# A change to a kernel

A Trainium2 kernel in raw Bass. Each change is traced through the code before it is run; then its result is given, and at the end why.

## The inputs

From the reference program:

~~~python
D_MODEL = 1024
BATCH = 1
SEQ = 512
DEPTH = 1
N_HEADS = 8
N_KV_HEADS = 2
HEAD_DIM = 64
Q_PER_KV = N_HEADS // N_KV_HEADS
ROT_DIM = HEAD_DIM // 4
ROPE_THETA = 500000.0
CMP_LEN = 32
CMP_STRIDE = 16
CMP_HIDDEN = 256
SLC_LEN = 64
SLC_TOPK = 16
WINDOW = 512
Q_BLOCK = 128
ATTN_WIDTH = N_HEADS * HEAD_DIM
KV_WIDTH = N_KV_HEADS * HEAD_DIM
SSM_WIDTH = 512
SSM_GROUP = 16
SSM_GROUPS = SSM_WIDTH // SSM_GROUP
SSM_STATE = 64
SSM_CHUNK = 128
D_FF = 2816
CONV_WIDTH = 3
EPS = 1e-6
NEG_INF = -1e30
FORCE_SCORE = 1e4
IN_SIZES = (ATTN_WIDTH, KV_WIDTH, KV_WIDTH, KV_WIDTH, KV_WIDTH, KV_WIDTH, KV_WIDTH,
            3 * N_HEADS, SSM_WIDTH, D_MODEL, D_MODEL)
IN_OFFSETS = tuple(int(v) for v in np.cumsum(IN_SIZES)[:-1])
D_IN = int(sum(IN_SIZES))
kernel_name = "hybrid_nsa_s5_convffn_block"
~~~

The reference program's inputs, by name, type and shape:

~~~text
x: float32 [1, 512, 1024]
positions: int32 [1, 512]
norm_mix: float32 [1, 1024]
w_in: float32 [1, 1024, 3864]
cmp_k_pe: float32 [1, 32, 64]
cmp_k_w1: float32 [1, 2048, 256]
cmp_k_w2: float32 [1, 256, 64]
cmp_v_pe: float32 [1, 32, 64]
cmp_v_w1: float32 [1, 2048, 256]
cmp_v_w2: float32 [1, 256, 64]
ssm_a_re: float32 [1, 32, 64]
ssm_a_im: float32 [1, 32, 64]
ssm_b_re: float32 [1, 32, 64, 16]
ssm_b_im: float32 [1, 32, 64, 16]
ssm_c_re: float32 [1, 32, 16, 64]
ssm_c_im: float32 [1, 32, 16, 64]
ssm_d: float32 [1, 512]
ssm_log_dt: float32 [1, 32]
ssm_w_glu: float32 [1, 512, 512]
w_proj_a: float32 [1, 512, 1024]
w_proj_b: float32 [1, 512, 1024]
w_out: float32 [1, 1024, 1024]
norm_ffn: float32 [1, 1024]
w_up: float32 [1, 1024, 5632]
conv_w: float32 [1, 3, 5632]
conv_b: float32 [1, 5632]
w_down: float32 [1, 2816, 1024]
norm_final: float32 [1024]
~~~

## The kernel

This version passes the check below. Parts that the changes do not touch are left out, as marked.

~~~python
from contextlib import ExitStack
import math
import numpy as np
import concourse.bass as bass
from concourse import mybir
from concourse.alu_op_type import AluOpType as ALU
ACT = mybir.ActivationFunctionType
F32 = mybir.dt.float32
F32R = mybir.dt.float32r
BF16 = mybir.dt.bfloat16
I32 = mybir.dt.int32
AX = mybir.AxisListType.X
P = 128
T = 512
D = 1024
KT = D // P
NQT = T // P
HD = 64
NKV = 2
REP = 4
NCMP = 31
NCP = 32
# ... lines 23 to 34 left out
RING = 4
# ... lines 36 to 42 left out
U_V = 0
# ... lines 44 to 48 left out
U_Q = (14, 16, 18, 21)
# ... lines 50 to 56 left out
VN = 256 + 24
CST = {}
# ... lines 59 to 61 left out
    at = 0
# ... lines 63 to 66 left out
N_CST = _columns(CST, [("ident", P), ("perm", P), ("causal", P), ("cadd", NQT * 64), ("c01", NQT * 64),
# ... lines 68 to 73 left out
    def __init__(self, eng, sem, start=0):
        self.eng, self.sem, self.n, self.reg, self.per, self.at = eng, sem, start, None, 0, 0
# ... lines 76 to 79 left out
    def wait(self, back=0):
# ... lines 81 to 86 left out
        self.reg, self.per, self.at = reg, per, self.n
# ... lines 88 to 91 left out
def build(nc, wst, xT, cst_d, pre_d, late_d, pos_d, outT):
    with ExitStack() as ctx:
        def at(name, shape, dt, offset):
            return nc.alloc_sbuf_tensor_at(name, shape, dt, offset=offset)
        def sem(name):
            return ctx.enter_context(nc.semaphore(name))
        K = 1024
# ... lines 99 to 102 left out
        wh = at("wh", [P, RING, KT, P], F32R, B0 + 48 * K)
        wl = at("wl", [P, RING, KT, P], F32R, B0 + 64 * K)
        wf = at("wf", [P, RING, KT, P], F32, B0 + 80 * K)
        late = at("late", [P, N_LATE], F32, B0 + 96 * K)
        cst = at("cst", [P, N_CST], F32, B0 + 97 * K)
        ones = at("ones", [P, P], F32, B0 + 101 * K)
        R0 = B0 + 102 * K
        q32 = at("q32", [P, REP, T], F32, R0)
        ksh = at("ksh", [P, 2, NKV, T], F32R, R0 + 8 * K)
        ksl = at("ksl", [P, 2, NKV, T], F32R, R0 + 16 * K)
        vst = at("vst", [P, NQT, 2 * NKV, P], F32R, R0 + 24 * K)
        kch = at("kch", [P, NKV, NCP], F32R, R0 + 32 * K)
        kcl = at("kcl", [P, NKV, NCP], F32R, R0 + 32 * K + 256)
        vcs = at("vcs", [2 * NCP, NKV, P], F32R, R0 + 32 * K + 512)
        gt = at("gt", [P, NQT, 24], F32, R0 + 33 * K + 512)
        identb = at("identb", [P, P], BF16, R0 + 34 * K)
        maskb = at("maskb", [P, P], BF16, R0 + 34 * K + 256)
        R1 = R0 + 34 * K + 512
        pre = at("pre", [P, N_PRE], F32, R1)
        cosT = at("cosT", [P, T], F32, R1 + 6 * K)
        sinT = at("sinT", [P, T], F32, R1 + 8 * K)
        xr = at("xr", [P, 2, T], F32, R1 + 10 * K)
        rt = at("rt", [P, 2, T], F32, R1 + 14 * K)
# ... lines 126 to 135 stand in the diff
        bb = at("bb", [P, 2, 2, NP, GH], F32, R1 + 42 * K - 256)
        ltab = at("ltab", [P, 2, HP, TC + 1, GH], F32, R1 + 46 * K - 256)
        ttab = at("ttab", [P, 2, HP, P], F32, R1 + 55 * K - 256)
        vre = at("vre", [P, 2, HP, NC], F32, R1 + 63 * K - 256)
        uin = at("uin", [P, 2 * HP, NC], F32, R1 + 67 * K + 256)
        rtab = at("rtab", [P, 2, HP, NC], F32, R1 + 18 * K)
        w2t = at("w2t", [P, 2, HP, P], F32, B0)
        ksb = at("ksb", [GH, 2 * HP, P], F32, B0)
        mtab = at("mtab", [P, 2 * HP, P], F32, B0 + 8 * K)
        atmp = at("atmp", [P, HP * (TC + 1) * GH], F32, R1 + 63 * K - 256)
        xs = at("xs", [P, 2, 2, HP, NC], F32, R1 + 55 * K - 256)
        ysb = at("ysb", [P, 2 * HP, NC], F32, R1 + 26 * K)
        uperm = at("uperm", [P, 2, TC, NC], F32, R1 + 10 * K)
        posi = at("posi", [P, T], I32, R1 + 22 * K)
# ... lines 150 to 152 left out
        def psum(i, *dims):
            v = bank[i][:]
            if not dims:
                return v
            n = int(np.prod(dims))
            names = "abcd"[:len(dims)]
            return v[:, 0:n].rearrange(f"p ({' '.join(names)}) -> p {' '.join(names)}",
                                       **dict(zip(names, dims)))
        def c(name, rows=slice(None)):
            return cst[rows, CST[name][0]:CST[name][1]]
        def pr(name, rows=slice(None)):
            return pre[rows, PRE[name][0]:PRE[name][1]]
        def lt(name):
            return late[:, LATE[name][0]:LATE[name][1]]
        x_in = [sem(f"x_in{i}") for i in range(4)]
        pre_in, cst_in, late_in, pos_in = sem("pre_in"), sem("cst_in"), sem("late_in"), sem("pos_in")
        x_back = sem("x_back")
        w_in = [sem(f"w_in{i}") for i in range(RING)]
        w_hi, w_lo, w_used = sem("w_hi"), sem("w_lo"), sem("w_used")
        sq_ok, ss_ok = sem("sq_ok"), sem("ss_ok")
        var_ok, sd_ok = sem("var_ok"), sem("sd_ok")
        ones_ok, zero_ok = sem("ones_ok"), sem("zero_ok")
        h_ok, hh_ok, hl_ok = sem("h_ok"), sem("hh_ok"), sem("hl_ok")
        dve, act = sem("dve"), sem("act")
        ang_ok, trig_ok = sem("ang_ok"), sem("trig_ok")
        bf_ok = sem("bf_ok")
# ... lines 179 to 184 stand in the diff
        perm_ok, roped = sem("perm_ok"), sem("roped")
        kh_ok = sem("kh_ok")
        u_put = [sem(f"u_put{i}") for i in range(4)]
        u_get = sem("u_get")
        sk_ok = sem("sk_ok")
        w2_ok, tr_ok, t_ok = sem("w2_ok"), sem("tr_ok"), sem("t_ok")
        l_ok, kk_ok, kse_ok = sem("l_ok"), sem("kk_ok"), sem("kse_ok")
        m_in = sem("m_in")
        vm_ok, ve_ok, xs_ok = sem("vm_ok"), sem("ve_ok"), sem("xs_ok")
        ym_ok, ye_ok, y_put, y_in = sem("ym_ok"), sem("ye_ok"), sem("y_put"), sem("y_in")
        FEAT = [U_KC, U_VC] + [U_U + i for i in range(4)]
        FEAT += [U_KSL, U_KWN] + list(U_Q)
        place = {u: n for n, u in enumerate(FEAT)}
        rope_place = {u: n for n, u in enumerate([U_KSL, U_KWN] + list(U_Q))}
# ... lines 199 to 204 left out
        yah = at("yah", [P, REP, T], F32R, R1)
        yal = at("yal", [P, REP, T], F32R, R1 + 8 * K)
        qs = at("qs", [P, NKV, T], F32R, R1 + 16 * K)
        prob = at("prob", [P, 1280], F32, R1 + 20 * K)
        pc = at("pc", [P, NQT, NKV, NCP], F32, R1 + 31 * K)
        small = at("small", [P, 40], F32, R1 + 32 * K)
        olo = at("olo", [P, T], F32, R1 + 33 * K)
        y32 = at("y32", [P, T], F32, R1 + 35 * K)
        graw = at("graw", [P, 2 * KT, T], F32, R1 + 39 * K)
# ... lines 214 to 231 left out
        yraw = at("yraw", [P, 4, TC, NC], F32, R0)
        yg = at("yg", [P, 4, T], F32, R0 + 8 * K)
        ygh = at("ygh", [P, 4, T], F32R, R0 + 16 * K)
        ygl = at("ygl", [P, 4, T], F32R, R0 + 24 * K)
        ybh = at("ybh", [P, 4, T], F32R, R0)
        ybl = at("ybl", [P, 4, T], F32R, R1 + 16 * K)
        yb = at("yb", [P, 2, T], F32, R1 + 25 * K)
# ... lines 239 to 241 left out
        sgl = at("sgl", [P, 2, T], F32, R1 + 29 * K)
        mt = at("mt", [P, 2, 2, T], F32, R0 + 16 * K)
        mgh = at("mgh", [P, KT, T], F32R, R1 + 39 * K)
        mgl = at("mgl", [P, KT, T], F32R, R1 + 55 * K)
        sg_ok, mg_ok = sem("sg_ok"), sem("mg_ok")
        ml_ok = sem("ml_ok")
        T0 = R0 + 88 * K
        gth = at("gth", [P, UPC, T], F32R, R0)
        gtl = at("gtl", [P, UPC, T], F32R, R0 + 44 * K)
# ... lines 251 to 253 left out
        sq2 = at("sq2", [P, T], F32, R0 + 8 * K)
        acc = at("acc", [P, T], F32, R0 + 12 * K)
        acc3 = at("acc3", [P, T], F32, T0 + 4 * K)
        nt = at("nt", [P, 3, T], F32, R0 + 24 * K)
# ... lines 258 to 270 left out
        def tensor_attention_to_end(pe, ready, three):
            M = nc.tensor
# ... lines 273 to 275 left out
            pe.wait_ge(gelu_ok, 4)
# ... lines 277 to 279 left out
            with pe.Fori(0, REP, 1) as r:
                def gates_part(j, part):
# ... lines 282 to 285 left out
                    for k in range(4 * part, 4 * part + 4):
                        ins = three(psum(0), wh[:, s, k], wl[:, s, k], hh[:, k], hl[:, k], k == 0, k == KT - 1)
                    if part:
                        ins.then_inc(w_used, 1)
                def scores(i):
                    kv, b = i // 2, i % 2
                    if i == 0:
                        pe.wait_ge(q_hi, r * 2 + 2)
                        pe.wait_ge(q_lo, r * 2 + 2)
                        for t in range(NQT):
                            for kv_ in range(NKV):
                                out = psum(3)[:, 256 + 64 * t + 32 * kv_:256 + 64 * t + 32 * kv_ + 32]
                                M.matmul(out, qs[:, kv_, P * t:P * t + P], kch[:, kv_], start=True, stop=False)
                                M.matmul(out, qs[:, kv_, P * t:P * t + P], kcl[:, kv_], start=False, stop=True)
                    for tiles in BANKS:
                        for t in tiles:
# ... lines 302 to 304 left out
                            M.matmul(out, qs[:, kv, P * t:P * t + P], ksh[:, b, kv, 0:n], start=True, stop=False)
                            M.matmul(out, qs[:, kv, P * t:P * t + P], ksl[:, b, kv, 0:n], start=False, stop=False)
                            ins = M.matmul(out[:, n - P:n], identb[:], maskb[:], start=False, stop=True)
                        ins.then_inc(s_ok, 1)
                def transposes(i):
# ... lines 310 to 312 left out
                    for kt in (0, 1, 3, 2):
                        if i == 1 and kt == 2:
                            for t in range(NQT):
                                M.matmul(psum(6)[64 * (t // 2):64 * (t // 2) + 64,
                                                 256 + P * (t % 2):256 + P * (t % 2) + P],
                                         pc[:, t].rearrange("p a b -> p (a b)"), c("ident"), start=True, stop=True)
                        bk, at_ = PT_AT[kt]
                        for t in range(kt, NQT):
                            col = at_ + P * (t - kt)
                            ins = M.transpose(psum(bk)[:, col:col + P], prob[:, P_AT[t] + P * kt:P_AT[t] + P * kt + P],
                                              c("ident"))
                        if kt != 1:
                            ins.then_inc(pt_ok, 1)
                def values_product(i):
# ... lines 327 to 331 left out
                    for kt in range(NQT):
                        n = T - P * kt
                        for x_ in (pth, ptl):
                            ins = M.matmul(psum(7)[:, P * kt:T], vst[:, kt, 2 * b + kv], x_[:, PS_AT[kt]:PS_AT[kt] + n],
                                           start=(b == 0 and kt == 0 and x_ is pth), stop=False)
                    if b:
                        pe.wait_ge(pch_ok, r * 2 + 2)
                        pe.wait_ge(pcl_ok, r * 2 + 2)
                        M.matmul(psum(7), vcs[:, kv], pcth[:], start=False, stop=False)
                        M.matmul(psum(7), vcs[:, kv], pctl[:], start=False, stop=True).then_inc(o_ok, 1)
# ... lines 342 to 361 left out
            for n in range(4):
# ... lines 363 to 367 left out
                for k in range(4):
                    if n == 0:
                        pe.wait_ge(ygl_ok, k + 1)
                    ins = three(psum(n), wh[:, s, 4 * (n % 2) + k], wl[:, s, 4 * (n % 2) + k], ygh[:, k], ygl[:, k],
# ... lines 372 to 374 left out
            with pe.Fori(0, 2, 1) as b:
                for j in range(4):
# ... lines 377 to 381 left out
                    for k in range(4):
                        three(psum(4 + 2 * (j % 2)), wh[:, s, k], wl[:, s, k], yah[:, k], yal[:, k], k == 0, k == 3)
                    if j == 0:
                        pe.wait_ge(ybl_ok, 4)
                    for k in range(4):
                        ins = three(psum(5 + 2 * (j % 2)), wh[:, s, 4 + k], wl[:, s, 4 + k], ybh[:, k], ybl[:, k],
                                    k == 0, k == 3)
                    ins.then_inc(w_used, 1)
            with pe.Fori(0, 2, 1) as b:
                for j in range(4):
# ... lines 392 to 394 left out
                    for k in range(KT):
                        if j == 0:
                            pe.wait_ge(ml_ok, k + 1)
                        ins = three(psum(j % 2), wh[:, s, k], wl[:, s, k], mgh[:, k], mgl[:, k], k == 0, k == KT - 1)
# ... lines 399 to 401 left out
            M.matmul(psum(7), ones[:], acc[:], start=True, stop=True).then_inc(ss2_ok, 1)
            pe.wait_ge(glus_ok, 4)
            with pe.Fori(0, UPC // 2, 1) as b:
                for j in range(4):
# ... lines 406 to 408 left out
                    for k in range(KT):
                        if j == 0:
                            pe.wait_ge(x2l_ok, k + 1)
                        ins = three(psum(2 + j % 2), wh[:, s, k], wl[:, s, k], hh[:, k], hl[:, k], k == 0, k == KT - 1)
                    ins.then_inc(w_used, 1)
            with pe.Fori(0, 2, 1) as b:
                for o in range(4):
                    pe.wait_ge(x2_ok, b * 4 + (o + 1))
                    for m in range(3):
# ... lines 418 to 420 left out
                        for k in range(8 * m, min(8 * m + 8, UPC)):
                            if o == 0:
                                pe.wait_ge(gl_ok, k + 1)
                            ins = three(psum(o % 2), wh[:, s, k % 8], wl[:, s, k % 8], gth[:, k], gtl[:, k],
# ... lines 425 to 427 left out
            M.matmul(psum(7), ones[:], acc3[:], start=True, stop=True).then_inc(ss2_ok, 1)
        def scalar_attention_to_end(a, prep):
# ... lines 430 to 433 left out
            def prep_next(base, j, reg, per):
# ... lines 435 to 437 left out
                A.activation(wh[:, u % RING], wf[:, u % RING], ACT.Copy).then_inc(w_hi, 1)
            with a.Fori(0, REP, 1) as r:
                def exps(i):
                    for n, tiles in enumerate(BANKS):
                        a.wait_ge(mx_ok, r * 12 + (3 * i + n + 1))
                        for t in tiles:
                            bk, at_ = S_AT[t]
                            w_ = P * (t + 1)
                            A.activation(prob[:, P_AT[t]:P_AT[t] + w_], psum(bk)[:, at_:at_ + w_], ACT.Exp,
                                         bias=nmx[:, t:t + 1], scale=1.0, accum_out=sums[:, t:t + 1]).then_inc(e_ok, 1)
                def his(i):
                    for n in range(3):
                        a.wait_ge(pt_ok, r * 12 + (3 * i + n + 1))
                        if i == 1 and n == 2:
                            for half in range(2):
                                A.activation(pcth[:, 256 * half:256 * half + 256],
                                             psum(6)[64 * half:64 * half + 64, 256:512], ACT.Copy).then_inc(pch_ok, 1)
                        w_ = 256 if n == 2 else 512
                        A.activation(pth[:, 512 * n:512 * n + w_], psum(4 + n)[:, 0:w_], ACT.Copy).then_inc(pth_ok, 1)
                def gate_raw(j):
                    prep_next(U_G, j, r, 4)
                    A.activation(graw[:, bass.ds(r * 4 + j, 1), :].rearrange("p a b -> p (a b)"), psum(0),
                                 ACT.Copy).then_inc(g_ok, 1)
                def out_lo(kv):
                    a.wait_ge(o_ok, r * 2 + (kv + 1))
                    a.wait_ge(o_free, r * 2 + (kv + 1))
                    A.activation(olo[0:HD], psum(7)[HD:P], ACT.Copy).then_inc(ol_ok, 1)
                for kv in range(NKV):
                    rows = slice(64 * kv, 64 * kv + 64)
                    A.activation(qs[rows, kv, :], q32[rows, bass.ds(r, 1), :].rearrange("p a b -> p (a b)"), ACT.Copy,
# ... lines 468 to 488 left out
            for i in range(4):
                A.activation(yg[:, i].rearrange("p (c j) -> p j c", j=TC), yraw[:, i],
                             ACT.Gelu_apprx_tanh).then_inc(ygelu, 1)
                a.wait_ge(ygelu, i + 1)
                A.activation(ygh[:, i], yg[:, i], ACT.Copy).then_inc(ygh_ok, 1)
# ... lines 494 to 500 left out
            for n in range(4):
# ... lines 502 to 511 left out
                A.activation(ybh[:, n], yb[:, n % 2], ACT.Copy).then_inc(ybh_ok, 1)
# ... lines 513 to 518 left out
            with a.Fori(0, UPC // 2, 1) as b:
                for p_ in range(2):
# ... lines 521 to 525 left out
                    A.activation(gth[:, bass.ds(b * 2 + p_, 1), :].rearrange("p a b -> p (a b)"), sl[:],
                                 ACT.Copy).then_inc(gh_ok, 1)
# ... lines 528 to 532 left out
        def vector_attention_to_end(v, own, tt, ts, stt):
# ... lines 534 to 542 left out
            with v.Fori(0, REP, 1) as r:
                own.enter(r, 52)
                def maxima(i):
                    for n, tiles in enumerate(BANKS):
# ... lines 547 to 549 left out
                        for t in tiles:
                            bk, at_ = S_AT[t]
                            w_ = P * (t + 1)
                            own.inc(V.tensor_reduce(small[:, 36 + t:37 + t], psum(bk)[:, at_:at_ + w_], AX, ALU.max))
# ... lines 554 to 573 left out
                def los(i):
                    for n in range(3):
                        v.wait_ge(pth_ok, r * 12 + (3 * i + n + 1))
                        cols = slice(512 * n, 512 * n + (256 if n == 2 else 512))
                        V.tensor_tensor(ptl[:, cols], psum(4 + n)[:, 0:cols.stop - cols.start],
                                        pth[:, cols].bitcast(F32), ALU.subtract).then_inc(ptl_ok, 1)
                    if i == 1:
                        v.wait_ge(pch_ok, r * 2 + 2)
                        for half in range(2):
                            cols = slice(256 * half, 256 * half + 256)
                            V.tensor_tensor(pctl[:, cols], psum(6)[64 * half:64 * half + 64, 256:512],
                                            pcth[:, cols].bitcast(F32), ALU.subtract).then_inc(pcl_ok, 1)
# ... lines 586 to 588 left out
                def flat4(x_):
                    return x_[:].rearrange("p a b c -> p (a b c)")
                pc8 = pc[:].rearrange("p a b c -> p (a b) c")
                v.wait_ge(q_hi, r * 2 + 2)
                for kv in range(NKV):
                    rows, other = slice(64 * kv, 64 * kv + 64), slice(64 - 64 * kv, 128 - 64 * kv)
                    V.scalar_tensor_tensor(out=qs[other, kv, :], in0=flat2(q32[rows, bass.ds(r, 1), :]),
                                           scalar=HD ** -0.5, in1=qs[rows, kv, :].bitcast(F32), op0=ALU.mult,
                                           op1=ALU.subtract).then_inc(q_lo, 1)
                maxima(0)
                own.step(V.tensor_reduce(cmx, pc8, AX, ALU.max))
                V.tensor_tensor(pc8, pc8, cmx.unsqueeze(2).to_broadcast([P, 8, NCP]), ALU.subtract).then_inc(cm_ok, 1)
# ... lines 601 to 606 left out
                c4 = csum.rearrange("p (a b) -> p a b", b=NKV)
# ... lines 608 to 623 left out
                V.tensor_tensor(flat2(yal[:, bass.ds(r, 1), :]), y32[:], flat2(yah[:, bass.ds(r, 1), :]).bitcast(F32),
                                ALU.subtract).then_inc(yl_ok, 1)
            own.leave(REP)
            for i in range(4):
                v.wait_ge(ygh_ok, i + 1)
                V.tensor_tensor(ygl[:, i], yg[:, i], ygh[:, i].bitcast(F32), ALU.subtract).then_inc(ygl_ok, 1)
            for n in range(4):
# ... lines 631 to 633 left out
                V.tensor_tensor(ybl[:, n], yb[:, n % 2], ybh[:, n].bitcast(F32), ALU.subtract).then_inc(ybl_ok, 1)
            own.step(V.memset(acc[:], 0.0))
            with v.Fori(0, 2, 1) as b:
                own.enter(b, 12)
                for j in range(4):
# ... lines 639 to 648 left out
                    V.tensor_tensor(flat2(mgl[:, blk, :]), mt[:, j % 2, 0], flat2(mgh[:, blk, :]).bitcast(F32),
                                    ALU.subtract).then_inc(ml_ok, 1)
            own.leave(2)
            v.wait_ge(x_back, 16)
            with v.Fori(0, 2, 1) as b:
                own.enter(b, 12)
                for j in range(4):
# ... lines 656 to 663 left out
                    V.scalar_tensor_tensor(out=flat2(hl[:, blk, :]), in0=xb, scalar=gain,
                                           in1=flat2(hh[:, blk, :]).bitcast(F32), op0=ALU.mult,
                                           op1=ALU.subtract).then_inc(x2l_ok, 1)
# ... lines 667 to 679 left out
            with v.Fori(0, UPC // 2, 1) as b:
                own.enter(b, 10)
                def convolved(j):
                    g_ = j % 2
                    w_ = [lt("cw")[:, bass.ds(b * 12 + (3 * j + k), 1)] for k in range(3)]
# ... lines 685 to 687 left out
                    ts(cv[:, g_], raw[:, j, 2:2 + T], w_[2], ALU.mult, lt("cb")[:, bass.ds(b * 4 + j, 1)], ALU.add)
                    stt(cv[:, g_], raw[:, j, 1:1 + T], w_[1], ALU.mult, cv[:, g_], ALU.add)
                    ins = V.scalar_tensor_tensor(out=cv[:, g_], in0=raw[:, j, 0:T], scalar=w_[0], in1=cv[:, g_],
# ... lines 691 to 695 left out
                for p_ in range(2):
# ... lines 697 to 702 left out
                    V.tensor_tensor(flat2(gtl[:, blk, :]), sl[:], flat2(gth[:, blk, :]).bitcast(F32),
                                    ALU.subtract).then_inc(gl_ok, 1)
# ... lines 705 to 727 left out
            def load(u, s, back):
                if back is not None:
                    sp.wait_ge(w_lo, back)
                sp.dma_start(wf[:, s], wst[u]).then_inc(w_in[s], 16)
            for s in range(RING):
                load(s, s, None)
            with sp.Fori(1, NU // RING, 1) as b:
                for s in range(RING):
                    load(b * RING + s, s, b * RING + (s - (RING - 1)))
            for u in range(NU - NU % RING, NU):
                load(u, u % RING, u - (RING - 1))
            store_output(sp)
# ... lines 740 to 745 stand in the diff
            def split(s, hi, used):
                g.wait_ge(w_hi, hi)
                if used is not None:
                    g.wait_ge(w_used, used)
                nc.gpsimd.tensor_tensor(wl[:, s], wf[:, s], wh[:, s].bitcast(F32),
                                        ALU.subtract).then_inc(w_lo, 1)
            for s in range(RING):
                split(s, s + 1, None)
            g.wait_ge(hl_ok, KT)
            nc.gpsimd.memset(mtab[:], 0.0).then_inc(zero_ok, 1)
            with g.Fori(1, NU // RING, 1) as b:
                for s in range(RING):
# ... lines 758 to 761 left out
        def _(a):
# ... lines 763 to 765 left out
            a.dma_start(cst[:], cst_d).then_inc(cst_in, 16)
            a.dma_start(posi[:], pos_d).then_inc(pos_in, 16)
            a.dma_start(late[:], late_d).then_inc(late_in, 16)
            def prep(u):
# ... lines 770 to 772 left out
                c_hi.inc(nc.scalar.activation(wh[:, u % RING], wf[:, u % RING], ACT.Copy))
# ... lines 774 to 784 left out
            for k in range(KT):
                a.wait_ge(h_ok, k + 1)
                nc.scalar.activation(hh[:, k], x32[:, k], ACT.Copy).then_inc(hh_ok, 1)
# ... lines 788 to 790 left out
            def values():
                a.wait_ge(w_used, 3)
                for t in range(NQT):
                    nc.scalar.activation(vst[:, t, :, 0:HD], psum(2 + t)[:, 0:256].rearrange("p (c d) -> p c d", d=HD),
                                         ACT.Copy)
                    nc.scalar.activation(gt[:, t, :], psum(2 + t)[:, 256:VN], ACT.Sigmoid).then_inc(v_hi, 1)
            def stack(n):
                if n:
                    a.wait_ge(fl_ok, 1)
                for kv in range(NKV):
                    src = psum(n % 2)[64 * kv:64 * kv + 64, :]
                    nc.scalar.activation(x2[0:64, kv, :], src, ACT.Copy)
                    ins = nc.scalar.activation(x2[64:128, kv, 0:T - 1], src[:, 1:T], ACT.Copy)
# ... lines 804 to 806 left out
            def u_block(i):
                n = place[U_U + i]
                if i >= 2:
                    a.wait_ge(u_put[i - 2], 16)
                c_out.step(nc.scalar.activation(uperm[:, i % 2], psum(n % 2)[:].rearrange("p (c j) -> p j c", j=TC),
                                                ACT.Copy))
                a.dma_start(u_scr[P * i:P * i + P], uperm[:, i % 2]).then_inc(u_put[i], 16)
            def rope_block(u):
                m = rope_place[u]
                if m < 2:
                    a.wait_ge(u_put[2 + m], 16)
                else:
                    a.wait_ge(roped, m - 1)
                c_out.inc(nc.scalar.activation(xr[:, m % 2], psum(place[u] % 2), ACT.Copy))
            def flat_hi(n):
# ... lines 822 to 828 stand in the diff
                    for half in range(2):
                        ins = nc.scalar.activation(ksh[64 * half:64 * half + 64, b, kv, :],
                                                   rt[64 * kv:64 * kv + 64, 1, :], ACT.Copy)
                        ins.then_inc(kh_ok, 1)
            def u_load(hf):
                for i in range(2 * hf, 2 * hf + 2):
                    a.wait_ge(u_put[i], 16)
                if hf:
                    a.wait_ge(ym_ok, 1)
                for m in range(TC):
                    a.dma_start(uin[GH * m:GH * m + GH],
                                u_scr.rearrange("(g h) j c -> h j g c", h=GH)[:, TC - 1 - m, 16 * hf:16 * hf + 16, :]
                                ).then_inc(u_get, 16)
            def turned(n):
                a.wait_ge(tr_ok, n + 1)
                if n == 2:
                    a.wait_ge(ym_ok, 1)
                for i in range(2):
                    nc.scalar.activation(ttab[:, n % 2, 4 * i:4 * i + 4, :].rearrange("p a b -> p (a b)"),
                                         psum(3 + i), ACT.Copy).then_inc(t_ok, 1)
            def toeplitz(hf):
                a.wait_ge(kk_ok, hf + 1)
                for q in range(4):
                    nc.scalar.activation(ksb[:, 4 * q:4 * q + 4, :].rearrange("p a b -> p (a b)"),
                                         psum(5)[32 * q:32 * q + GH, :], ACT.Copy).then_inc(kse_ok, 1)
                a.wait_ge(kse_ok, 4 * hf + 4)
# ... lines 855 to 861 stand in the diff
                                ksb[:, :, 0:GH * (TC - j)]).then_inc(m_in, 16)
            def sums(hf):
                a.wait_ge(vm_ok, hf + 1)
                a.wait_ge(l_ok, hf + 1)
                for i in range(2):
                    nc.scalar.activation(vre[:, i].rearrange("p a b -> p (a b)"), psum(3 + i),
                                         ACT.Copy).then_inc(ve_ok, 1)
            def y_store(hf):
                a.wait_ge(ym_ok, hf + 1)
                if hf:
                    a.wait_ge(y_put, 16 * TC)
                else:
                    a.wait_ge(fll_ok, 2)
                for i in range(2):
                    ins = nc.scalar.activation(ysb[:, 8 * i:8 * i + 8, :].rearrange("p a b -> p (a b)"),
                                               psum(3 + i), ACT.Copy)
                    ins.then_inc(ye_ok, 1)
                a.wait_ge(ye_ok, 2 * hf + 2)
                for j in range(TC):
                    a.dma_start(y_scr.rearrange("(g h) j c -> h j g c", h=GH)[:, j, 16 * hf:16 * hf + 16, :],
# ... lines 882 to 905 stand in the diff
            after = {
                2: [values],
                3: [lambda: stack(0), lambda: flat_hi(0)],
                4: [lambda: stack(1)],
                5: [lambda: u_block(0)], 6: [lambda: u_block(1)], 7: [lambda: u_block(2), lambda: u_load(0)],
                8: [lambda: u_block(3)],
                10: [lambda: rope_block(U_KSL)],
# ... lines 913 to 919 stand in the diff
                21: [lambda: rope_block(U_Q[3]), lambda: y_store(0), lambda: u_load(1), lambda: turned(2)],
                22: [lambda: gelu(1), lambda: turned(3)],
            }
            for v in range(U_G):
                if v in after:
                    feature_done(v)
# ... lines 926 to 931 stand in the diff
            y_store(1)
            scalar_attention_to_end(a, prep)
        @block.vector
        def _(v):
            own = Count(v, dve)
            V = nc.vector
            def tt(o, x, y, op):
                own.step(V.tensor_tensor(o, x, y, op))
            def ts(o, x, s1, op1, s2=None, op2=None):
                if op2 is None:
                    own.step(V.tensor_scalar(o, x, s1, None, op1))
                else:
                    own.step(V.tensor_scalar(o, x, s1, s2, op1, op2))
# ... lines 945 to 959 left out
            ts(S["k"], S["k"], MAGIC, ALU.subtract)
# ... lines 961 to 964 left out
            ts(S["t0"], S["t0"], MAGIC, ALU.subtract)
            tt(S["t1"], S["k"], S["t0"], ALU.subtract)
# ... lines 967 to 987 left out
            def h_lo(k):
                v.wait_ge(hh_ok, k + 1)
                c_hl.inc(V.tensor_tensor(hl[:, k], x32[:, k], hh[:, k].bitcast(F32), ALU.subtract))
# ... lines 991 to 1002 left out
            ts(cosT[:], cosT[:], MAGIC, ALU.subtract)
# ... lines 1004 to 1013 left out
            own.step(V.tensor_copy(identb[:], c("ident")))
            V.tensor_copy(maskb[:], c("causal")).then_inc(bf_ok, 1)
            for t in range(NQT):
                v.wait_ge(v_hi, t + 1)
                V.tensor_tensor(vst[:, t, :, HD:P], psum(2 + t)[:, 0:256].rearrange("p (c d) -> p c d", d=HD),
                                vst[:, t, :, 0:HD].bitcast(F32), ALU.subtract).then_inc(v_lo, 1)
            def flat(n):
                v.wait_ge(out_ok, n + 1)
                if n:
                    v.wait_ge(fll_ok, 1)
                pe = pr("pev" if n else "pek").unsqueeze(2).to_broadcast([P, 16, NCMP])
                for kv in range(NKV):
                    span = x2[:, kv, :]
                    src = bass.AP(tensor=span.tensor, offset=span.offset, ap=[list(span.ap[0]), [2, 16], [16, NCMP]])
# ... lines 1028 to 1034 stand in the diff
            flat(1)
            tt(S["th"], pr("aim"), S["dt"], ALU.mult)
            ts(S["k"], S["th"], 1 / TWO_PI, ALU.mult, MAGIC, ALU.add)
            ts(S["k"], S["k"], MAGIC, ALU.subtract)
            for part in (C1, C2, C3):
                stt(S["th"], S["k"], -part, ALU.mult, S["th"], ALU.add)
            ts(S["th"], S["th"], 0.5, ALU.mult)
            tt(S["r"], S["th"], S["th"], ALU.mult)
            horner(S["s"], S["r"], [1 / math.factorial(13), -1 / math.factorial(11), f[9], -f[7], f[5], -f[3]])
            stt(S["s"], S["s"], 1.0, ALU.add, S["th"], ALU.mult)
            horner(S["co"], S["r"], [1 / math.factorial(12), -f[10], f[8], -f[6], f[4], -f[2]])
            ts(S["co"], S["co"], 1.0, ALU.add)
            stt(S["c1"], S["s"], -2.0, ALU.mult, S["s"], ALU.mult)
# ... lines 1048 to 1062 left out
            tt(S["fi"], S["fi"], S["t0"], ALU.subtract)
# ... lines 1064 to 1067 left out
            def square(zr, zi, xr_, xi):
# ... lines 1069 to 1071 left out
                tt(zr, S["t0"], S["t1"], ALU.subtract)
# ... lines 1073 to 1082 left out
            def power(lo, hi, by):
# ... lines 1084 to 1089 left out
                tt(zr, zr, prod[:, 0:n], ALU.subtract)
# ... lines 1091 to 1101 left out
            tt(bbar[:, 0], bbar[:, 0], t2, ALU.subtract)
# ... lines 1103 to 1106 left out
            for e in range(2):
                rows = slice(64 * e, 64 * e + 64)
                own.step(V.tensor_copy(bb[rows, :, e], bbar[rows]))
            def cplx(dst_r, dst_i, pr_, pi_, qr, qi, tmp, negate=False, last=own):
                tt(dst_r, pr_, qr, ALU.mult)
                tt(tmp, pi_, qi, ALU.mult)
                tt(dst_r, dst_r, tmp, ALU.subtract)
                tt(dst_i, pr_, qi, ALU.mult)
                tt(tmp, pi_, qr, ALU.mult)
                if negate:
                    last.step(V.scalar_tensor_tensor(out=dst_i, in0=dst_i, scalar=-1.0, in1=tmp, op0=ALU.mult,
                                                     op1=ALU.subtract))
                else:
                    last.step(V.tensor_tensor(dst_i, dst_i, tmp, ALU.add))
            def input_table(hf):
                pairs = slice(HP * hf, HP * hf + HP)
# ... lines 1123 to 1130 left out
            def output_table(hf):
                pairs = slice(HP * hf, HP * hf + HP)
# ... lines 1133 to 1140 left out
            def phases(hf):
                pairs = slice(HP * hf, HP * hf + HP)
                own.step(V.memset(rtab[:, 0, :, 0:1], 1.0))
                own.step(V.memset(rtab[:, 1, :, 0:1], 0.0))
                for i in range(6):
                    m = 2 ** i
                    u_ = [S[f"u{m}{x}"][:, pairs].unsqueeze(2).to_broadcast([P, HP, m]) for x in "ri"]
                    lo, hi = slice(0, m), slice(m, 2 * m)
                    cplx(rtab[:, 0, :, hi], rtab[:, 1, :, hi], rtab[:, 0, :, lo], rtab[:, 1, :, lo], u_[0], u_[1],
                         rt[:, 0].rearrange("p (a b) -> p a b", a=HP)[:, :, lo])
            def skips():
                own.step(V.memset(skip[:], 0.0))
                V.tensor_tensor(skip[0:GH], c("eye16", slice(0, GH)).unsqueeze(1).to_broadcast([GH, G, GH]),
                                pr("d", slice(0, GH)).unsqueeze(2).to_broadcast([GH, G, GH]),
                                ALU.mult).then_inc(sk_ok, 1)
            def states(hf):
# ... lines 1157 to 1165 left out
                tt(z[1], z[1], t3, ALU.subtract)
# ... lines 1167 to 1179 left out
            def rope(n, dst):
                v.wait_ge(perm_ok, n + 1)
                w = NCMP if n == ROPE_CMP else T
                src = kcs[:] if n == ROPE_CMP else xr[:, (n - (n > ROPE_CMP)) % 2]
                at_ = slice(31, None, 16) if n == ROPE_CMP else slice(None)
# ... lines 1185 to 1187 left out
            def keys_lo(b):
                v.wait_ge(kh_ok, 4 * b + 4)
                for kv in range(NKV):
                    rows, other = slice(64 * kv, 64 * kv + 64), slice(64 - 64 * kv, 128 - 64 * kv)
                    own.step(V.tensor_tensor(ksl[rows, b, kv, :], rt[rows, 1, :], ksh[rows, b, kv, :].bitcast(F32),
                                             ALU.subtract))
                    own.inc(V.tensor_copy(ksl[other, b, kv, :], ksl[rows, b, kv, :].bitcast(F32)))
                own.wait()
            def compressed_keys_lo():
                v.wait_ge(kh_ok, 12)
                for kv in range(NKV):
                    rows, other = slice(64 * kv, 64 * kv + 64), slice(64 - 64 * kv, 128 - 64 * kv)
                    own.step(V.tensor_tensor(kcl[rows, kv, 0:NCMP], rt[rows, 1, 0:NCMP],
                                             kch[rows, kv, 0:NCMP].bitcast(F32), ALU.subtract))
                    own.step(V.tensor_copy(kcl[other, kv, 0:NCMP], kcl[rows, kv, 0:NCMP].bitcast(F32)))
            def compressed_values_lo():
                v.wait_ge(cmpe_ok, 3)
                for kv in range(NKV):
                    rows = slice(NCP * kv, NCP * kv + NCMP)
                    V.tensor_tensor(vcs[rows, kv, HD:P], psum(5)[rows, 0:HD], vcs[rows, kv, 0:HD].bitcast(F32),
                                    ALU.subtract).then_inc(vc_ok, 1)
# ... lines 1209 to 1220 left out
            rope(4, rt[:, 1, 0:NCMP])
# ... lines 1222 to 1231 left out
        def _(pe):
            M = nc.tensor
            def ready(u):
                pe.wait_ge(w_lo, u + 1)
            def three(out, s_hi, s_lo, m_hi, m_lo, first, last):
                M.matmul(out, s_hi, m_hi, start=first, stop=False)
                M.matmul(out, s_hi, m_lo, start=False, stop=False)
                return M.matmul(out, s_lo, m_hi, start=False, stop=last)
            pe.wait_ge(ones_ok, 1)
            for k in range(KT):
                pe.wait_ge(sq_ok, k + 1)
                M.matmul(psum(7), ones[:], xr[:, k % 2], start=(k == 0), stop=(k == KT - 1)).then_inc(ss_ok, 1)
            for m in range(3):
                ready(U_V + m)
                for kk in range(3 if m < 2 else 2):
                    k = 3 * m + kk
                    pe.wait_ge(hl_ok, k + 1)
                    w_ = [b_[:, (U_V + m) % RING].rearrange("p a b -> p (a b)")[:, kk * VN:(kk + 1) * VN]
                          for b_ in (wh, wl)]
                    for t in range(NQT):
                        tok = slice(P * t, P * t + P)
                        ins = three(psum(2 + t)[:, 0:VN], hh[:, k, tok], hl[:, k, tok], w_[0], w_[1],
                                    k == 0, k == KT - 1)
                ins.then_inc(w_used, 1)
            def feature(u):
                n = place[u]
                ready(u)
                if n >= 2:
                    pe.wait_ge(out_ok, n - 1)
                for k in range(KT):
                    ins = three(psum(n % 2), wh[:, u % RING, k], wl[:, u % RING, k], hh[:, k], hl[:, k],
                                k == 0, k == KT - 1)
                ins.then_inc(w_used, 1)
            def compress(u, n, m):
                ready(u)
# ... lines 1267 to 1281 stand in the diff
                    pe.wait_ge(cmpe_ok, 1)
                else:
                    pe.wait_ge(kse_ok, 4)
                w2 = pr("w2v" if n else "w2k").rearrange("p (a b) -> p a b", b=HD)
                for kv in range(NKV):
                    for hc in range(2):
                        if n:
                            ins = M.matmul(psum(5)[NCP * kv:NCP * kv + NCMP, 0:HD], g32[:, hc, kv, :], w2[:, hc, :],
                                           start=(hc == 0), stop=(hc == 1))
                        else:
                            ins = M.matmul(psum(5)[64 * kv:64 * kv + 64, 0:NCMP], w2[:, hc, :], g32[:, hc, kv, :],
                                           start=(hc == 0), stop=(hc == 1))
                ins.then_inc(cmp_ok, 1)
            def partner(n):
                src = kcs[:] if n == ROPE_CMP else xr[:, (n - (n > ROPE_CMP)) % 2]
                w = NCMP if n == ROPE_CMP else T
# ... lines 1298 to 1306 left out
                M.matmul(psum(2)[:, 0:w], c("perm"), src, start=True, stop=True).then_inc(perm_ok, 1)
            def turn(n):
# ... lines 1309 to 1316 left out
                for i in range(HP):
                    ins = M.transpose(psum(3 + i // 4)[:, P * (i % 4):P * (i % 4) + P], w2t[:, n % 2, i], c("ident"))
                ins.then_inc(tr_ok, 1)
            def lag_blocks(hf):
# ... lines 1321 to 1324 left out
                for gl in range(2 * HP):
                    q, col = gl // 4, P * (gl % 4)
                    for i in range(2):
                        ins = M.matmul(psum(5)[32 * q:32 * q + GH, col:col + P],
# ... lines 1329 to 1331 left out
                    ins = M.matmul(psum(5)[32 * q:32 * q + GH, col:col + GH], c("eye16"),
                                   skip[:, 2 * HP * hf + gl, :], start=False, stop=True)
                ins.then_inc(kk_ok, 1)
            def chunk_sums(hf):
                pe.wait_ge(t_ok, 4 * hf + 4)
                pe.wait_ge(u_get, 16 * TC * (hf + 1))
                for i in range(2):
                    for gl in range(2 * HP):
                        e, hp = gl % 2, gl // 2
                        ins = M.matmul(psum(3 + i)[64 * e:64 * e + 64, NC * hp:NC * hp + NC],
                                       ttab[:, i, hp, 64 * e:64 * e + 64], uin[:, gl, :], start=True, stop=True)
                ins.then_inc(vm_ok, 1)
            def ssm_out(hf):
# ... lines 1345 to 1347 left out
                for hp in range(HP):
                    at_ = NC * (2 * hp % 8)
                    out = psum(3 + hp // 4)[:, at_:at_ + 2 * NC]
                    for i in range(2):
                        M.matmul(out, ltab[:, i, hp, 1:TC + 1, :].rearrange("p a b -> p (a b)"),
                                 xs[:, i, :, hp, :], start=(i == 0), stop=False)
                    for e in range(2):
                        ins = M.matmul(out[:, NC * e:NC * e + NC], mtab[:, 2 * hp + e, :], uin[:, 2 * hp + e, :],
                                       start=False, stop=(e == 1))
                ins.then_inc(ym_ok, 1)
            for u in [U_KC, U_VC] + [U_U + i for i in range(4)]:
                feature(u)
            compress(U_W1K[0], 0, 0)
            feature(U_KSL)
            compress(U_W1K[1], 0, 1)
            partner(0)
            feature(U_KWN)
            turn(0)
            compress(U_W1K[2], 0, 2)
            partner(1)
            feature(U_Q[0])
# ... lines 1369 to 1374 stand in the diff
            compress(U_W1V[0], 1, 0)
            compress_out(0)
            partner(3)
            feature(U_Q[2])
            compress(U_W1V[1], 1, 1)
            compress(U_W1V[2], 1, 2)
            partner(4)
            feature(U_Q[3])
            ssm_out(0)
            partner(5)
            turn(2)
# ... lines 1386 to 1391 stand in the diff
            ssm_out(1)
            tensor_attention_to_end(pe, ready, three)
def _blocks(w):
    return w.reshape(-1, P, w.shape[1]).transpose(1, 0, 2)
def _pack(i):
    g = {n: np.asarray(a) for n, a in i.items()}
    w_in = g["w_in"][0]
    off = np.cumsum([0, 512] + 6 * [128] + [24, 512, 1024, 1024])
    q0, kc0, vc0, ks0, vs0, kw0, vw0, ng0, u0, ga0, gb0 = off[:11]
    wst = np.zeros((NU, P, KT * P), np.float32)
    def put(u, a, at=0):
        a = np.asarray(a).reshape(P, -1)
        wst[u][:, at:at + a.shape[1]] = a
    wb = _blocks(w_in)
    gates = [ng0 + (kv * REP + r) * 3 + br for br in range(3) for r in range(REP) for kv in range(NKV)]
# ... lines 1407 to 1411 left out
    for r, u in enumerate(U_Q):
        cols = np.r_[[q0 + (kv * REP + r) * HD + d for kv in range(NKV) for d in range(HD)]]
# ... lines 1414 to 1424 left out
    rows = [(kv * REP + r) * HD + d for r in range(REP) for kv in range(NKV) for d in range(HD)]
    pa, pb = _blocks(g["w_proj_a"][0][rows]), _blocks(g["w_proj_b"][0])
    wo, up, dn = _blocks(g["w_out"][0]), _blocks(g["w_up"][0]), _blocks(g["w_down"][0])
    for o in range(KT):
        cols = slice(P * o, P * o + P)
# ... lines 1430 to 1437 left out
    cst = np.zeros((P, N_CST), np.float32)
    def cput(name, a):
        a = np.asarray(a, np.float32).reshape(np.shape(a)[0], -1)
        cst[:a.shape[0], CST[name][0]:CST[name][1]] = a
    cput("ident", np.eye(P))
    perm = np.zeros((P, P))
    for kv in range(NKV):
# ... lines 1445 to 1451 left out
    ok = (np.arange(NCP)[None, None, :] * 16 + 31 <= t) & (np.arange(NCP) < NCMP)
    ok = np.broadcast_to(ok[:, :, None, :], (P, NQT, NKV, NCP))
# ... lines 1454 to 1488 left out
    return {"wst": wst.reshape(NU, P, KT, P), "xT": xT, "cst": cst, "pre": pre, "late": late, "pos": pos}
_DT = {"pos": I32}
_ORDER = ("wst", "xT", "cst", "pre", "late", "pos")
# ... lines 1492 to 1504 left out
~~~

## The check

Each version is built for the chip and then run in the instruction-level simulator with its race detector on. The run must end, and the outputs must be finite and agree with the reference within bounds. A version can fail by a data race, a semaphore race, a deadlock, NaN or inf, wrong values, a read of memory that it has not written, or a refusal by the build. The simulator fills memory that was never written with NaN and refuses most reads of bytes that still belong to an earlier tile.

## Change 1, to the kernel above

~~~diff
--- before.py
+++ after.py
@@ -126,10 +126,11 @@
         skip = at("skip", [P, G, GH], F32, R1 + 22 * K)
         x2 = at("x2", [P, NKV, T], F32, R1 + 18 * K)
         fl32 = at("fl32", [P, 16, NKV, NCMP], F32, R1 + 26 * K)
-        flh = at("flh", [P, 16, NKV, NCMP], F32R, R1 + 30 * K)
-        fll = at("fll", [P, 16, NKV, NCMP], F32R, R1 + 34 * K)
+        flh = at("flh", [P, 17, NKV, NCMP], F32R, R1 + 30 * K)
+        fll = at("fll", [P, 17, NKV, NCMP], F32R, R1 + 30 * K + 4224)
+        htok = [at("htok0", [NKV * NCMP, 256], F32, R0 + 6 * K), at("htok1", [NKV * NCMP, 256], F32, R1 + 30 * K)]
         kcs = at("kcs", [P, NCMP], F32, R0 + 33 * K + 896)
-        g32 = at("g32", [P, 2, NKV, NCMP], F32, R1 + 38 * K)
+        g32 = at("g32", [P, 2, NKV, NCMP], F32, R1 + 5568)
         sm = at("sm", [P, 32, NP], F32, R1 + 38 * K + 512)
         pw = at("pw", [P, 2, TC + 1, NP], F32, R1 + 40 * K + 512)
         bbar = at("bbar", [P, 2, NP, GH], F32, R1 + 24 * K)
@@ -179,6 +180,7 @@
         v_hi, v_lo = sem("v_hi"), sem("v_lo")
         out_ok = sem("out_ok")
         fl_ok, flh_ok, fll_ok = sem("fl_ok"), sem("flh_ok"), sem("fll_ok")
+        hid_ok, hidt_ok = sem("hid_ok"), sem("hidt_ok")
         gelu_ok = sem("gelu_ok")
         vc_ok = sem("vc_ok")
         cmp_ok, cmpe_ok = sem("cmp_ok"), sem("cmpe_ok")
@@ -740,6 +742,8 @@
         @block.gpsimd
         def _(g):
             nc.gpsimd.memset(ones[:], 1.0).then_inc(ones_ok, 1)
+            for x_ in (flh, fll):
+                nc.gpsimd.memset(x_[:, 16].bitcast(F32), 0.0).then_inc(zero_ok, 1)
             nc.gpsimd.memset(kch[:].bitcast(F32), 0.0).then_inc(zero_ok, 1)
             nc.gpsimd.memset(kcl[:].bitcast(F32), 0.0).then_inc(zero_ok, 1)
             nc.gpsimd.memset(vcs[:].bitcast(F32), 0.0).then_inc(zero_ok, 1)
@@ -822,7 +826,7 @@
                 a.wait_ge(fl_ok, n + 1)
                 if n:
                     a.wait_ge(w_used, U_W1K[3] + 1)
-                nc.scalar.activation(flh[:], fl32[:], ACT.Copy).then_inc(flh_ok, 1)
+                nc.scalar.activation(flh[:, 0:16], fl32[:], ACT.Copy).then_inc(flh_ok, 1)
             def keys(b):
                 a.wait_ge(roped, b + 1)
                 for kv in range(NKV):
@@ -855,7 +859,7 @@
                 if hf:
                     a.wait_ge(ym_ok, 1)
                 else:
-                    a.wait_ge(zero_ok, 4)
+                    a.wait_ge(zero_ok, 6)
                 for m in range(TC):
                     j = TC - 1 - m
                     a.dma_start(mtab[GH * m:GH * m + GH, :, GH * j:P],
@@ -882,24 +886,27 @@
                                 ysb[GH * j:GH * j + GH]).then_inc(y_put, 16)
             def gelu(n):
                 a.wait_ge(w_used, (U_W1V if n else U_W1K)[3] + 1)
+                nc.scalar.activation(htok[n][:], psum(6)[0:NKV * NCMP, 0:256], ACT.Gelu_apprx_tanh).then_inc(hid_ok, 1)
+            def hidden(n):
+                a.wait_ge(hidt_ok, n + 1)
                 if n:
                     a.wait_ge(cmp_ok, 1)
                 for i in range(2):
-                    nc.scalar.activation(g32[:, i].rearrange("p a b -> p (a b)"), psum(6 + i)[:, 0:62],
-                                         ACT.Gelu_apprx_tanh).then_inc(gelu_ok, 1)
+                    nc.scalar.activation(g32[:, i].rearrange("p a b -> p (a b)"), psum(7)[:, 62 * i:62 * i + 62],
+                                         ACT.Copy).then_inc(gelu_ok, 1)
             def kcmp_out():
                 a.wait_ge(cmp_ok, 1)
                 nc.scalar.activation(kcs[:], psum(5)[:, 0:NCMP], ACT.Copy).then_inc(cmpe_ok, 1)
             def kcmp_hi():
                 a.wait_ge(roped, ROPE_CMP + 1)
-                a.wait_ge(zero_ok, 3)
+                a.wait_ge(zero_ok, 5)
                 for kv in range(NKV):
                     for half in range(2):
                         nc.scalar.activation(kch[64 * half:64 * half + 64, kv, 0:NCMP],
                                              rt[64 * kv:64 * kv + 64, 1, 0:NCMP], ACT.Copy).then_inc(kh_ok, 1)
             def vcmp_hi():
                 a.wait_ge(cmp_ok, 2)
-                a.wait_ge(zero_ok, 3)
+                a.wait_ge(zero_ok, 5)
                 for kv in range(NKV):
                     nc.scalar.activation(vcs[NCP * kv:NCP * kv + NCMP, kv, 0:HD],
                                          psum(5)[NCP * kv:NCP * kv + NCMP, 0:HD], ACT.Copy).then_inc(cmpe_ok, 1)
@@ -913,7 +920,7 @@
                 12: [lambda: rope_block(U_KWN), lambda: turned(0), lambda: keys(0)],
                 14: [lambda: rope_block(U_Q[0]), lambda: turned(1), lambda: keys(1)],
                 15: [lambda: gelu(0), lambda: flat_hi(1)],
-                16: [lambda: rope_block(U_Q[1])],
+                16: [lambda: rope_block(U_Q[1]), lambda: hidden(0)],
                 17: [lambda: sums(0), lambda: toeplitz(0), kcmp_out],
                 18: [lambda: rope_block(U_Q[2])],
                 20: [kcmp_hi],
@@ -926,6 +933,7 @@
                     for f in after[v]:
                         f()
                 prep(v + RING)
+            hidden(1)
             sums(1)
             vcmp_hi()
             toeplitz(1)
@@ -1028,7 +1036,7 @@
                     (c_fl if kv else own).step(V.tensor_tensor(fl32[:, :, kv, :], src, pe, ALU.add))
             def flat_lo(n):
                 v.wait_ge(flh_ok, n + 1)
-                V.tensor_tensor(fll[:], fl32[:], flh[:].bitcast(F32), ALU.subtract).then_inc(fll_ok, 1)
+                V.tensor_tensor(fll[:, 0:16], fl32[:], flh[:, 0:16].bitcast(F32), ALU.subtract).then_inc(fll_ok, 1)
             c_fl, c_w2, c_l, c_xs, c_roped = (Count(v, s_) for s_ in (fl_ok, w2_ok, l_ok, xs_ok, roped))
             flat(0)
             flat_lo(0)
@@ -1267,15 +1275,22 @@
                 if m == 0:
                     pe.wait_ge(fll_ok, n + 1)
                     if n:
-                        pe.wait_ge(gelu_ok, 2)
+                        pe.wait_ge(hid_ok, 1)
+                    else:
+                        pe.wait_ge(zero_ok, 2)
                 for i in range(4):
-                    for hc in range(2):
-                        w_ = [b_[:, u % RING].rearrange("p a b -> p (a b)")[:, 256 * i + P * hc:256 * i + P * hc + P]
-                              for b_ in (wh, wl)]
-                        x_ = [b_[:, 4 * m + i].rearrange("p a b -> p (a b)") for b_ in (flh, fll)]
-                        ins = three(psum(6 + hc)[:, 0:62], w_[0], w_[1], x_[0], x_[1], m == 0 and i == 0,
-                                    m == 3 and i == 3)
+                    w_ = [b_[:, u % RING].rearrange("p a b -> p (a b)")[:, 256 * i:256 * i + 256] for b_ in (wh, wl)]
+                    x_ = [b_[:, 4 * m + i:4 * m + i + 2].rearrange("p c a b -> p (c a b)") for b_ in (flh, fll)]
+                    ins = three(psum(6)[0:4 * NCMP, 0:256], x_[0], x_[1], w_[0], w_[1], m == 0 and i == 0,
+                                m == 3 and i == 3)
                 ins.then_inc(w_used, 1)
+            def compress_turn(n):
+                pe.wait_ge(hid_ok, n + 1)
+                rows = slice(0, NKV * NCMP)
+                for i in range(2):
+                    ins = M.matmul(psum(7)[:, 62 * i:62 * i + 62], htok[n][:, P * i:P * i + P],
+                                   cst[rows, CST["ident"][0]:CST["ident"][0] + NKV * NCMP], start=True, stop=True)
+                ins.then_inc(hidt_ok, 1)
             def compress_out(n):
                 pe.wait_ge(gelu_ok, 2 * n + 2)
                 if n:
@@ -1369,6 +1384,7 @@
             turn(1)
             compress(U_W1K[3], 0, 3)
             lag_blocks(0)
+            compress_turn(0)
             feature(U_Q[1])
             partner(2)
             chunk_sums(0)
@@ -1386,6 +1402,7 @@
             compress(U_W1V[3], 1, 3)
             turn(3)
             partner(6)
+            compress_turn(1)
             chunk_sums(1)
             compress_out(1)
             lag_blocks(1)
~~~

### Trace

1. Hunks in order.
 - Allocation: `flh` and `fll` grow to 17 blocks, and `fll` moves to R1+30K+4224. `htok` has two [62,256] F32 tiles, at R0+6K and R1+30K. `g32` moves to R1+5568.
 - Semaphores `hid_ok` and `hidt_ok` are added.
 - gpsimd: two memsets of block 16, each raising `zero_ok`.
 - `flat_hi` writes `flh[:, 0:16]`.
 - `toeplitz` now waits for `zero_ok` 6 instead of 4.
 - `gelu` writes `htok` from bank 6. The new `hidden` copies bank 7 to `g32`. `kcmp_hi` and `vcmp_hi` wait for 5 instead of 3.
 - `hidden(0)` joins after[16], and `hidden(1)` follows the loop.
 - `flat_lo` writes blocks 0:16.
 - `compress` makes x stationary and w moving into `psum(6)[0:124, 0:256]`. `compress_turn` is new.
 - The two `compress_turn` calls are placed.

2. Bytes. One block is 2·31·4 = 248, so 17 blocks are 4216. `flh` covers R1+30720..34936 and `fll` 34944..39160. `sm` starts at 38K+512 = 39424, so there is no overlap. `fll` now covers the old `g32` place, 38912 and up, and `g32` has left it.

3. Does the new `g32` hit `pre`? `g32` is 2·62·4 = 496 bytes, R1+5568..6064, and `cosT` starts at 6144. `pre` may have at most 1392 columns. The PRE list is left out, but the uses suggest pek and pev 32, w2k and w2v 256, three 16-wide vectors 48, B and C at 1024, and d 32, a sum of exactly 1392, or 5568 bytes. The offset fits that estimate. The later tenant `yah` is written in the attention loop. The tensor queue passes `compress_out(1)`, the last reader of `g32`, before it.

4. `htok0` is R0+6144..7168, inside `q32[:, 3]`. That slice receives Q3's rope result, which needs a partner product issued long after `compress_turn(0)`. Matmuls complete in program order, by the Trainium skill's page on TensorE, so the `perm_ok` that releases rope also shows that the reader of `htok0` has finished. Whether an earlier scratch tensor sits there is left out (`prod`, `t2`).

5. `htok1` is R1+30720..31744, over `flh` blocks 0 to 4. `gelu(1)` waits `w_used, U_W1V[3] + 1`, raised by the last compress matmul, so all tensor reads of `flh` are done. The vector read in `flat_lo(1)` was complete before `fll_ok` 2, on which that compress waited. `ysb` is 16·64·4 = 4096 bytes from 26K and ends at 30K, so it only touches.

6. Compress arithmetic. For m=0, i=0, the slice 0:2 flattened as `p (c a b)` gives 124 stationary columns. Output rows 0..61 are block 0 times weight slice 0, and rows 62..123 are block 1 times the same slice, an unused product. For m=1, i=2 the blocks are 6:8, with block 6 useful. For m=3, i=3 the slice is 15:17, where block 16 is the zero block. The useful rows sum block c against weight c over 16 steps, the old sum transposed. `three(out, x_hi, x_lo, w_hi, w_lo)` keeps hi·hi, hi·lo and lo·hi. The 256 fp32 columns are 1 KiB, inside one bank. Operands are F32R on both sides, as in the token-major value product.

7. Could the unused rows be NaN? Blocks 0..15 are written by `flat_hi` and `flat_lo`, which the tensor side awaits through `fll_ok`. Block 16 is zeroed with the F32 bitcast, and `compress` at n=0 waits `zero_ok, 2`. Block 16 is not rewritten: both producers stop at 16, and `htok1` ends far below it.

8. `zero_ok` order: flh 1, fll 2, kch 3, kcl 4, vcs 5, mtab 6. The old thresholds 3 and 4 become 5 and 6. All increments come from one queue. The skill warns that Pool cores are not synchronised between instructions, but an instruction completes only when all eight cores report, and each core takes instructions in order, so count 2 cannot be reached by a later memset. The printed waits all moved.

9. `compress_turn`: stationary `htok[n][:, 128i:128i+128]` is 62 by 128 and moving identity is 62 by 62, both F32 and starting at partition 0. The output is 128 by 62 at bank 7 columns 0..61 and 62..123. Does the second `start=True` damage the first result? `first_mm` clears bits, not data, and nothing accumulates further, so the first result stays. `hidden` copies these to `g32[:, i]`, with columns (kv, n) as `compress_out` reads them. Gelu before transposition is elementwise, hence equal.

10. PSUM reuse. Bank 6: the V pass starts after `hid_ok` 1, which `gelu(0)` raises on completing its read. Bank 7: turn 1 follows `compress_out(0)`, whose wait `gelu_ok` 2 means `hidden(0)` has finished reading. The early sum of squares in bank 7 was consumed before `hl_ok`. After turn 1, `compress_out(1)` waits `gelu_ok` 4 before attention can touch bank 7, and `compress_turn(1)` waited `hid_ok` 2 for bank 6. `gelu_ok` still totals 4, so `pe.wait_ge(gelu_ok, 4)` holds.

11. `g32` reuse: `hidden(1)` keeps `cmp_ok` 1, so `compress_out(0)` has read the old values. `gelu(1)` lost that wait, but writes a different tile.

12. Can `compress_turn(0)` deadlock? It waits for `gelu(0)` in after[15], which needs `w_used` 16, given by the compress just before. Scalar must first finish after[14]: `turned(1)` needs `turn(1)`, issued earlier, and `keys(1)` needs `roped` 2, fed by `partner(1)`, also earlier. The vector order around `rope(1)` is left out, though `states(0)` needs `sums(0)` in after[17], which follows `keys(1)`, so rope 1 must already precede it. `hidden(0)` in after[16] waits on a product issued before `feature(16)`.

13. Late side: tensor runs compress 22, `turn(3)`, `partner(6)`, `compress_turn(1)`, `chunk_sums(1)`. Scalar runs `gelu(1)`, `turned(3)`, `prep`, `hidden(1)`, `sums(1)`. `hid_ok` 2 comes ahead of `turned(3)`, and `hidt_ok` 2 comes ahead of `chunk_sums(1)`, which `sums(1)` awaited already. No cycle appears.

14. Weighing: no printed line yields a fault. The riskiest new access is `g32` directly behind `pre`, closed by the 1392-column estimate. Next is block 16 of `flh` and `fll`, closed by `pe.wait_ge(zero_ok, 2)`. Left-out scratch placement at R0+6K, or early scratch under the new memsets, is the remaining doubt. The forecast is that the version passes.

Verdict before the run: it passes the check (chance of passing: 85 in 100).

### Result

The version passed the check.

## Why change 1 passed

A near version failed with a data race:

~~~text
RaceCondition: Single-core race (core 0)
WRITE(htok1_79) without proper synchronization with prior op READ(ysb_96) that updates y_put to 16, but this WRITE only waited on y_put >= 0. The prior op is SDMA packets on HWDGE queue of Activation (qActDynamicHW) engines 0,1,2,3,4,5,6,7,8,9,10,11,12,13,14,15 (#24 on engine 0).
Prior Instruction I-510 : ACT DMACopy wait:S[ye_ok]>=2 out=[dt.float32@y_scr_set:[[512, 16], [8192, 16], [1, 64]]] in=[dt.float32@ysb_96_set:[[1024, 16], [64, 16], [1, 64]]] queue=qActDynamicHW mode=Copy oob_is_err=True cce_op=AluOpType.bypass single_packet=False ant_dge_precooked=True  update:S[y_put]+=16
[cut]
~~~

From that version to this one:

~~~diff
--- before.py
+++ after.py
@@ -127,7 +127,7 @@
         x2 = at("x2", [P, NKV, T], F32, R1 + 18 * K)
         fl32 = at("fl32", [P, 16, NKV, NCMP], F32, R1 + 26 * K)
-        flh = at("flh", [P, 17, NKV, NCMP], F32R, R1 + 26 * K + 3968)
-        fll = at("fll", [P, 17, NKV, NCMP], F32R, R1 + 26 * K + 3968 + 4224)
-        htok = [at("htok0", [NKV * NCMP, 256], F32, R0 + 6 * K), at("htok1", [NKV * NCMP, 256], F32, R1 + 26 * K + 3968)]
+        flh = at("flh", [P, 17, NKV, NCMP], F32R, R1 + 30 * K)
+        fll = at("fll", [P, 17, NKV, NCMP], F32R, R1 + 30 * K + 4224)
+        htok = [at("htok0", [NKV * NCMP, 256], F32, R0 + 6 * K), at("htok1", [NKV * NCMP, 256], F32, R1 + 30 * K)]
         kcs = at("kcs", [P, NCMP], F32, R0 + 33 * K + 896)
         g32 = at("g32", [P, 2, NKV, NCMP], F32, R1 + 5568)
~~~

The change most easily breaks where `htok1` meets `ysb`. `y_store(0)` stands in the `after` table at 21 and starts DMAs that read `ysb`. `gelu(1)` stands at 22 and writes `htok1` after waiting only on `w_used`. Nothing there waits on `y_put`, so only separate bytes keep the two apart. `ysb` starts at R1+26624 and holds 1024 floats per partition, the row step printed in the message. It therefore ends at R1+30720.

This version has `at("htok1", [NKV * NCMP, 256], F32, R1 + 30 * K)`, and 30K is 30720, so the two touch without overlap.

The near version put `htok1` at `R1 + 26 * K + 3968`, which is 30592. That covers the last 128 bytes of each `ysb` row on the 62 partitions used. Its message names this pair: WRITE(htok1) against the READ(ysb) of I-510, with the write having "only waited on y_put >= 0".

The deciding rule comes from the message and the DMA skill page: only the full completion count shows that a DMA has finished. Being issued earlier from the same engine does not.

On a chip. No chip run of this version is shown, and a pass in the simulator leaves that open.

The trace in hindsight. The forecast was right. Step 5 decided it: `ysb` is 4096 bytes from 26K and ends at 30K, exactly where `htok1` starts, the edge the near version crossed by 128 bytes. The step did not mention that no `y_put` wait exists in `gelu(1)`, and step 14 ranked `g32` behind `pre` as riskiest instead.



Step 3 rested on an estimate of the left-out PRE list. Steps 4 and 14 left scratch placement open, and step 12 leaned on a left-out vector order. The pass settles for the simulator that no race or deadlock arises from these; the exact 1392-column count stays unprinted.

To carry over. When a scratch tile is placed by hand over retired buffers, compute its byte range against every neighbour that an outstanding DMA may still read, and where they overlap look for a wait on that DMA's full completion count.
